# SwiGLU block product order, one-tile residual stream and start-up loads of the trunk kernel

A Trainium2 kernel in Tile, reviewed for correctness before it was run.

## The reference

~~~python
import jax, jax.numpy as jnp
from jax import lax
import numpy as np
D_MODEL = 1024
BATCH = 1
SEQ = 512
DEPTH = 2
CHUNK = 64
N_EVEN = (DEPTH + 1) // 2
N_ODD = DEPTH // 2
EPS = 1e-6
ROPE_THETA = 10000.0
GM_GROUPS = 4
GM_GROUP_DIM = 128
GM_WIDTH = GM_GROUPS * GM_GROUP_DIM
GM_BLOCK = 128
MLA_HEADS = 8
MLA_Q_RANK = 384
MLA_KV_RANK = 256
MLA_NOPE = 64
MLA_ROPE = 32
MLA_V = 64
MLA_QK = MLA_NOPE + MLA_ROPE
ATTN_BLOCK = 128
EVEN_IN = 2 * GM_WIDTH + MLA_Q_RANK + MLA_KV_RANK + MLA_ROPE
EVEN_MIX = GM_WIDTH + MLA_HEADS * MLA_V
RET_HEADS = 4
RET_QK = 256
RET_V = 512
ODD_IN = 2 * RET_HEADS * RET_QK + 2 * RET_HEADS * RET_V
ODD_MIX = RET_HEADS * RET_V
D_FF = -(-8 * D_MODEL // (3 * 256)) * 256
kernel_name = "hybrid_gmlp_mla_retention_trunk"
def rmsnorm(x, g):
    xf = x.astype(jnp.float32)
    y = xf * lax.rsqrt(jnp.mean(xf * xf, axis=-1, keepdims=True) + EPS)
    return (y * g.astype(jnp.float32)).astype(x.dtype)
def rope(x, pos):
    half = x.shape[-1] // 2
    inv = ROPE_THETA ** (-jnp.arange(half, dtype=jnp.float32) / half)
    ang = pos.astype(jnp.float32)[:, None] * inv[None, :]
    cos = jnp.cos(ang)[None, :, None, :]
    sin = jnp.sin(ang)[None, :, None, :]
    xf = x.astype(jnp.float32)
    x1, x2 = xf[..., :half], xf[..., half:]
    return jnp.concatenate([x1 * cos - x2 * sin, x2 * cos + x1 * sin], axis=-1).astype(x.dtype)
def spatial_gating(u, v, v_norm, w_s, b_s):
    B, S, _ = u.shape
    n = S // GM_BLOCK
    v = rmsnorm(v.reshape(B, S, GM_GROUPS, GM_GROUP_DIM), v_norm)
    cid = jnp.arange(GM_BLOCK) // CHUNK
    w = jnp.where((cid[None, :] <= cid[:, None])[None], w_s, 0)
    vb = v.reshape(B, n, GM_BLOCK, GM_GROUPS, GM_GROUP_DIM)
    s = jnp.einsum('gts,bnsgc->bntgc', w, vb) + b_s.T[:, :, None]
    ub = u.reshape(B, n, GM_BLOCK, GM_GROUPS, GM_GROUP_DIM)
    return (ub * s).reshape(B, S, GM_WIDTH)
def block_causal_attention(q, k, v):
    S = q.shape[1]
    scale = MLA_QK ** -0.5
    chunk_id = jnp.arange(S) // CHUNK
    outs = []
    for start in range(0, S, ATTN_BLOCK):
        end = start + ATTN_BLOCK
        s = jnp.einsum('bqhd,bkhd->bhqk', q[:, start:end], k[:, :end]).astype(jnp.float32) * scale
        mask = chunk_id[None, :end] <= chunk_id[start:end, None]
        p = jax.nn.softmax(jnp.where(mask, s, -jnp.inf), axis=-1).astype(v.dtype)
        outs.append(jnp.einsum('bhqk,bkhd->bqhd', p, v[:, :end]))
    return jnp.concatenate(outs, axis=1)
def mla(c_q, c_kv, k_pe, q_a_norm, w_uq, kv_a_norm, w_ukv, q_norm, k_norm, pos):
    B, S, _ = c_q.shape
    q = (rmsnorm(c_q, q_a_norm) @ w_uq).reshape(B, S, MLA_HEADS, MLA_QK)
    kv = (rmsnorm(c_kv, kv_a_norm) @ w_ukv).reshape(B, S, MLA_HEADS, MLA_NOPE + MLA_V)
    k = jnp.concatenate([kv[..., :MLA_NOPE],
                         jnp.broadcast_to(k_pe[:, :, None, :], (B, S, MLA_HEADS, MLA_ROPE))], axis=-1)
    v = kv[..., MLA_NOPE:]
    q = rmsnorm(q, q_norm)
    k = rmsnorm(k, k_norm)
    q = jnp.concatenate([q[..., :MLA_NOPE], rope(q[..., MLA_NOPE:], pos)], axis=-1)
    k = jnp.concatenate([k[..., :MLA_NOPE], rope(k[..., MLA_NOPE:], pos)], axis=-1)
    o = block_causal_attention(q, k, v)
    return o.reshape(B, S, MLA_HEADS * MLA_V)
def even_mixer(h, w_in, gm_v_norm, gm_w_s, gm_b_s, q_a_norm, w_uq, kv_a_norm, w_ukv,
               q_norm, k_norm, w_out, pos):
    z = h @ w_in
    o1 = GM_WIDTH
    o2 = 2 * GM_WIDTH
    o3 = o2 + MLA_Q_RANK
    o4 = o3 + MLA_KV_RANK
    u = jax.nn.gelu(z[..., :o1])
    v = jax.nn.gelu(z[..., o1:o2])
    a = spatial_gating(u, v, gm_v_norm, gm_w_s, gm_b_s)
    b = mla(z[..., o2:o3], z[..., o3:o4], z[..., o4:], q_a_norm, w_uq, kv_a_norm, w_ukv,
            q_norm, k_norm, pos)
    return jnp.concatenate([a, b], axis=-1) @ w_out
def retention(q, k, v):
    B, S, H, dk = q.shape
    dv = v.shape[-1]
    n = S // CHUNK
    lg = jnp.log(1.0 - 2.0 ** (-5.0 - jnp.arange(H, dtype=jnp.float32)))
    j = jnp.arange(CHUNK, dtype=jnp.float32)
    diff = j[:, None] - j[None, :]
    dmask = jnp.where(diff >= 0, jnp.exp(lg[:, None, None] * jnp.maximum(diff, 0.0)), 0.0)
    xi = jnp.exp(lg[:, None] * (j + 1.0))[None, :, :, None]
    zeta = jnp.exp(lg[:, None] * (CHUNK - 1.0 - j))[None, :, :, None]
    g_chunk = jnp.exp(lg * CHUNK)[None, :, None, None]
    def to_chunks(t):
        return t.astype(jnp.float32).reshape(B, n, CHUNK, H, -1).transpose(1, 0, 3, 2, 4)
    qc = to_chunks(q)
    kc = to_chunks(k) * (dk ** -0.5)
    vc = to_chunks(v)
    def step(state, inp):
        qi, ki, vi = inp
        a = jnp.einsum('bhjd,bhmd->bhjm', qi, ki) * dmask
        o = jnp.einsum('bhjm,bhme->bhje', a, vi) + jnp.einsum('bhjd,bhde->bhje', qi, state) * xi
        state = state * g_chunk + jnp.einsum('bhmd,bhme->bhde', ki * zeta, vi)
        return state, o
    state0 = jnp.zeros((B, H, dk, dv), jnp.float32)
    _, o = lax.scan(step, state0, (qc, kc, vc))
    return o.transpose(1, 0, 3, 2, 4).reshape(B, S, H, dv)
def odd_mixer(h, w_in, out_norm, w_out, pos):
    B, S, _ = h.shape
    nq = RET_HEADS * RET_QK
    nv = RET_HEADS * RET_V
    z = h @ w_in
    q = rope(z[..., :nq].reshape(B, S, RET_HEADS, RET_QK), pos)
    k = rope(z[..., nq:2 * nq].reshape(B, S, RET_HEADS, RET_QK), pos)
    v = z[..., 2 * nq:2 * nq + nv].reshape(B, S, RET_HEADS, RET_V)
    g = z[..., 2 * nq + nv:]
    o = rmsnorm(retention(q, k, v), out_norm)
    o = o.reshape(B, S, nv).astype(h.dtype) * jax.nn.silu(g)
    return o @ w_out
def swiglu(h, w_gate, w_up, w_down):
    return (jax.nn.silu(h @ w_gate) * (h @ w_up)) @ w_down
def setup_inputs(seed: int = 0) -> dict:
    key = jax.random.key(seed)
    ks = jax.random.split(key, 24)
    f32 = jnp.float32
    def w(k, shape, fan_in):
        return jax.random.normal(k, shape, f32) * (fan_in ** -0.5)
    def gain(k, shape):
        return 1.0 + 0.1 * jax.random.normal(k, shape, f32)
    return {
        "x": jax.random.normal(ks[0], (BATCH, SEQ, D_MODEL), f32),
        "norm_mix": gain(ks[1], (DEPTH, D_MODEL)),
        "norm_ffn": gain(ks[2], (DEPTH, D_MODEL)),
        "even_w_in": w(ks[3], (N_EVEN, D_MODEL, EVEN_IN), D_MODEL),
        "gm_v_norm": gain(ks[4], (N_EVEN, GM_GROUPS, GM_GROUP_DIM)),
        "gm_w_s": w(ks[5], (N_EVEN, GM_GROUPS, GM_BLOCK, GM_BLOCK), GM_BLOCK),
        "gm_b_s": gain(ks[6], (N_EVEN, GM_GROUPS, GM_BLOCK)),
        "mla_q_a_norm": gain(ks[7], (N_EVEN, MLA_Q_RANK)),
        "mla_w_uq": w(ks[8], (N_EVEN, MLA_Q_RANK, MLA_HEADS * MLA_QK), MLA_Q_RANK),
        "mla_kv_a_norm": gain(ks[9], (N_EVEN, MLA_KV_RANK)),
        "mla_w_ukv": w(ks[10], (N_EVEN, MLA_KV_RANK, MLA_HEADS * (MLA_NOPE + MLA_V)), MLA_KV_RANK),
        "mla_q_norm": gain(ks[11], (N_EVEN, MLA_QK)),
        "mla_k_norm": gain(ks[12], (N_EVEN, MLA_QK)),
        "even_w_out": w(ks[13], (N_EVEN, EVEN_MIX, D_MODEL), EVEN_MIX),
        "odd_w_in": w(ks[14], (N_ODD, D_MODEL, ODD_IN), D_MODEL),
        "ret_out_norm": gain(ks[15], (N_ODD, RET_HEADS, RET_V)),
        "odd_w_out": w(ks[16], (N_ODD, ODD_MIX, D_MODEL), ODD_MIX),
        "ffn_w_gate": w(ks[17], (DEPTH, D_MODEL, D_FF), D_MODEL),
        "ffn_w_up": w(ks[18], (DEPTH, D_MODEL, D_FF), D_MODEL),
        "ffn_w_down": w(ks[19], (DEPTH, D_FF, D_MODEL), D_FF),
    }
def reference(x, norm_mix, norm_ffn, even_w_in, gm_v_norm, gm_w_s, gm_b_s,
              mla_q_a_norm, mla_w_uq, mla_kv_a_norm, mla_w_ukv, mla_q_norm, mla_k_norm,
              even_w_out, odd_w_in, ret_out_norm, odd_w_out,
              ffn_w_gate, ffn_w_up, ffn_w_down):
    pos = jnp.arange(x.shape[1])
    for l in range(DEPTH):
        i = l // 2
        h = rmsnorm(x, norm_mix[l])
        if l % 2 == 0:
            mix = even_mixer(h, even_w_in[i], gm_v_norm[i], gm_w_s[i], gm_b_s[i],
                             mla_q_a_norm[i], mla_w_uq[i], mla_kv_a_norm[i], mla_w_ukv[i],
                             mla_q_norm[i], mla_k_norm[i], even_w_out[i], pos)
        else:
            mix = odd_mixer(h, odd_w_in[i], ret_out_norm[i], odd_w_out[i], pos)
        x = x + mix
        h = rmsnorm(x, norm_ffn[l])
        x = x + swiglu(h, ffn_w_gate[l], ffn_w_up[l], ffn_w_down[l])
    return x
_drawn_inputs = setup_inputs
def setup_inputs(seed=0):
    import zlib
    import numpy as np
    out = dict(_drawn_inputs(seed))
    spreads = {}
    factors = {'mla_q_a_norm': 5.007, 'mla_kv_a_norm': 3.423, 'mla_q_norm': 3.027, 'mla_k_norm': 4.822}
    for name, (base, spread) in spreads.items():
        noise = np.random.default_rng([zlib.crc32(name.encode()), seed]).standard_normal(out[name].shape)
        drawn = base * np.exp(spread * noise) if base else spread * noise
        out[name] = __import__('jax').numpy.asarray(drawn.astype(out[name].dtype))
    for name, factor in factors.items():
        out[name] = (out[name] * factor).astype(out[name].dtype)
    return out
~~~

## The kernel before

This version passed the check below.

Parts that the change does not touch are left out, as marked.

~~~python
from contextlib import ExitStack
import numpy as np
import concourse.bass as bass
import concourse.tile as tile
from concourse import mybir
from concourse._compat import with_exitstack
from concourse.masks import make_identity
F32 = mybir.dt.float32
F32R = mybir.dt.float32r
AF = mybir.ActivationFunctionType
ALU = mybir.AluOpType
AX = mybir.AxisListType
P = 128
D = 1024
S = 512
KD = D // P
NT = S // P
EPS = 1e-6
FF = 2816
MF = FF // P
H0 = 8
NOPE = 64
ROPE = 32
QK0 = 96
RH = 4
NEG = -1e30
PAIRS = MF // 2
FF_PARTS = ((0, 4), (4, 8), (8, 11))
def ffn_steps():
    steps = [("whole", 0)]
    for p0, p1 in FF_PARTS:
        for p in range(max(p0, 1), p1):
            if p == 1:
                steps.append(("A11", p))
            steps += [("S1", p), ("S2", p), ("A12", p), ("S3", p)]
            if p + 1 < PAIRS:
                steps.append(("A11", p + 1))
            steps += [("A22", p), ("S4", p)]
        steps.append(("down", (p0, p1)))
    return steps
def tape_spec():
    out = []
    c = lambda a, n: np.arange(a, a + n)
    def load(name, k0, nk, cols, streams=False):
        key = (name, k0, int(cols[0]))
        block = (key, [(name, k0 + k, cols) for k in range(nk)], streams)
        out.append((key, ("load", block), nk, len(cols)))
    for m in range(2):
        load("even_w_in", 0, 8, c(1408 + 128 * m, 128))
    for m in range(3):
        load("even_w_in", 0, 8, c(1024 + 128 * m, 128))
    for k in range(0, 8, 2):
        load("even_w_in", k, 2, c(512, 512), True)
    head = np.arange(8)[:, None] * 128
    load("mla_w_ukv", 0, 2, (head + np.arange(64)[None]).ravel(), True)
    load("mla_w_ukv", 0, 2, (head + 64 + np.arange(64)[None]).ravel(), True)
    for k in range(3):
        load("mla_w_uq", k, 1, c(0, 768), True)
    for m in range(4):
        load("even_w_in", 0, 8, c(128 * m, 128))
    for k in (0, 4):
        for m in range(4):
            load("even_w_out", k, 4, c(256 * m, 256))
    def ffn(layer):
        gate, up, down = (f"ffn_w_{n}{layer}" for n in ("gate", "up", "down"))
        def block(i, j, p):
            cols = c(256 * p + 128 * i, 128)
            pieces = [(w, 2 * k + j, cols) for k in range(KD // 2) for w in (gate, up)]
            return ((gate, p, i, j), pieces, False)
        for name, p in ffn_steps():
            key = (layer, p, name)
            if name == "whole":
                for m in (2 * p, 2 * p + 1):
                    for w in (gate, up):
                        load(w, 0, 8, c(128 * m, 128))
                continue
            if name == "down":
                k0, k1 = 2 * p[0], 2 * p[1]
                for m in range(8):
                    load(down, k0, k1 - k0, c(128 * m, 128))
                continue
            how = {
                "A11": ("load", block(0, 0, p)),
                "A12": ("load", block(0, 1, p)),
                "A22": ("load", block(1, 1, p)),
                "S1": ("sum", block(1, 0, p), block(1, 1, p)),
                "S3": ("sum", block(1, 0, p), block(0, 0, p)),
                "S2": ("add", (layer, p, "A11"), (layer, p, "S1")),
                "S4": ("add", (layer, p, "A12"), (layer, p, "S2")),
            }[name]
            out.append((key, how, KD // 2, 256))
    def odd_out(h):
        for m in range(4):
            load("odd_w_out", 4 * h, 4, c(256 * m, 256))
    ffn(0)
    for h in range(RH):
        for base in (0, 1024):
            for m in range(2):
                load("odd_w_in", 0, 8, c(base + 256 * h + 128 * m, 128))
        for k in range(0, 8, 2):
            load("odd_w_in", k, 2, c(2048 + 512 * h, 512), True)
        for m in range(4):
            load("odd_w_in", 0, 8, c(4096 + 512 * h + 128 * m, 128))
        if h:
            odd_out(h - 1)
# ... lines 106 to 116 left out
CHUNK = 1024
HALF = 256
SHORT = 64
# ... lines 120 to 131 left out
class Tape:
    DEPTH = 4
# ... lines 134 to 140 left out
    def load(self, pieces=1):
# ... lines 142 to 144 left out
        hi = self.parts.tile([P, CHUNK], F32R, name="w_hi")
        lo = self.parts.tile([P, CHUNK], F32R, name="w_lo")
# ... lines 147 to 149 left out
        else:
            t = self.raw.tile([P, CHUNK], F32, name="w_raw")
        self.raws[key] = t
        src = []
        if how[0] != "add":
            for b in how[1:]:
                at = self.begin[b[0]]
                src.append(self.wtape[at : at + P * w].rearrange("(p w) -> p w", p=P))
        for i in range(pieces):
            c = slice(i * w // pieces, (i + 1) * w // pieces)
            if src:
                nc.sync.dma_start(out=t[:, c], in_=src[0][:, c])
            for more in src[1:]:
                nc.gpsimd.dma_start(out=t[:, c], in_=more[:, c], accum_op=ALU.add)
            nc.scalar.copy(hi[:, c], t[:, c])
            nc.vector.tensor_tensor(
# ... lines 166 to 169 left out
    def next(self):
        if len(self.made) == self.at:
            self.load()
        got = self.made[self.at]
        self.made[self.at] = None
        self.at += 1
        return got
    def ahead(self):
        while len(self.made) < min(self.at + self.DEPTH, len(self.spec)):
            self.load()
@with_exitstack
def trunk_kernel(ctx: ExitStack, tc: tile.TileContext, a: dict, out: bass.AP):
    nc = tc.nc
    const = ctx.enter_context(tc.tile_pool(name="const", bufs=1))
    parts = ctx.enter_context(tc.tile_pool(name="parts", bufs=Tape.DEPTH))
    res = ctx.enter_context(tc.tile_pool(name="res", bufs=1))
    small = ctx.enter_context(tc.tile_pool(name="small", bufs=4))
    norm = ctx.enter_context(tc.tile_pool(name="norm", bufs=1))
    hres = ctx.enter_context(tc.tile_pool(name="hres", bufs=1))
    ps = ctx.enter_context(tc.tile_pool(name="ps", bufs=8, space=bass.MemoryType.PSUM))
    env = {}
    def new_tmp(stack, bufs=2):
        env["tmp"] = stack.enter_context(tc.tile_pool(name="tmp", bufs=bufs, reuse_waits="tile"))
    def tmp(shape, name, **kw):
        return env["tmp"].tile(shape, F32, name=name, **kw)
    def bank(name="bank"):
        return ps.tile([P, S], F32, name=name, tag="bank")
    tape = Tape(nc, parts, a["wtape"])
    def new_raw(stack, bufs):
        tape.raw = stack.enter_context(tc.tile_pool(name="raw", bufs=bufs))
    gains = const.tile([P, 4, KD], F32, name="gains")
    nc.scalar.dma_start(out=gains, in_=a["gains"])
    x = [res.tile([P, S], F32, name=f"x{k}") for k in range(KD)]
    ident = const.tile([P, P], F32, name="ident")
    make_identity(nc, ident)
    ones = const.tile([P, P], F32, name="ones")
    nc.vector.memset(ones, 1.0)
    mhalf = const.tile([P, 1], F32, name="mhalf")
    nc.vector.memset(mhalf, -0.5)
    table = const.tile([P, 1], F32, name="table")
    nc.scalar.activation(table, mhalf, AF.Square)
    warm = bank("warm")
    for _ in range(12):
        nc.tensor.matmul(warm[:, :P], ones, ones, start=True, stop=True)
    def f32(t):
        return t.bitcast(F32)
    def split(dst_hi, dst_lo, src):
        nc.scalar.copy(dst_hi, src)
        nc.vector.tensor_tensor(dst_lo, src, f32(dst_hi), op=ALU.subtract)
    def mm3(acc, stat, mov, start, stop, d=HALF):
        (sh, sl), (mh, ml) = stat, [turns(m, d) for m in mov]
        nc.tensor.matmul(acc, sh, mh, start=start, stop=False)
        nc.tensor.matmul(acc, sh, ml, start=False, stop=False)
        nc.tensor.matmul(acc, sl, mh, start=False, stop=stop)
    def rsqrt(r, v, count):
        nc.vector.tensor_scalar(r, v, 1.0 / count, EPS, op0=ALU.mult, op1=ALU.add)
        half = mhalf[:, None, :].to_broadcast(r.shape) if len(r.shape) == 3 else mhalf.to_broadcast(r.shape)
        nc.gpsimd.tensor_tensor(r, r, half, op=ALU.pow)
    class Norm:
        def __init__(self):
            self.acc = None
        def add(self, t):
            if self.acc is None:
                self.acc = norm.tile([P, S], F32, name="ssum", bufs=2)
                nc.scalar.activation(self.acc, t, AF.Square)
                return
            sq = norm.tile([P, S], F32, name="sq", bufs=2)
            nc.scalar.activation(sq, t, AF.Square)
            nc.vector.tensor_tensor(self.acc, self.acc, sq, op=ALU.add)
        def columns(self, count):
            acc = bank("ps_norm")
            for i in range(NT):
                cols = slice(i * P, (i + 1) * P)
                nc.tensor.transpose(acc[:, cols], self.acc[:, cols], ident)
            self.r = small.tile([P, NT], F32, name="rs_r4")
# ... lines 245 to 248 left out
        def rows(self, keep, name="R"):
            acc = bank("ps_norm")
            for i in range(NT):
                nc.tensor.matmul(
                    acc[:, i * P : (i + 1) * P],
                    self.r[:, i : i + 1].to_broadcast([P, P]),
                    ident,
                    start=True,
                    stop=True,
                    is_transpose=True,
                )
            r = keep.tile([P, S], F32, name=name)
            nc.scalar.copy(r, acc)
            return r
        def kept_columns(self, keep):
            r = keep.tile([P, NT], F32, name="rcol")
            nc.vector.tensor_copy(r, self.r[:, :NT])
            return r
    def h_tiles(k):
        return (
            hres.tile([P, S], F32R, name=f"h_hi{k}"),
            hres.tile([P, S], F32R, name=f"h_lo{k}"),
        )
    def scaled_parts(which, k):
        hi, lo = h_tiles(k)
        g = gains[:, which, k : k + 1]
# ... lines 275 to 279 left out
    def project(h, n=1, name="ps_mm", d=HALF):
        w = [tape.next() for _ in range(n)]
        accs = [bank(name) for _ in range(n)]
        nk = w[0][0].shape[1]
        for k in range(nk):
            for (hi, lo), acc in zip(w, accs):
                mm3(acc, (hi[:, k, :], lo[:, k, :]), h[k], k == 0, k == nk - 1, d)
        tape.ahead()
        return accs[0] if n == 1 else accs
    def project_tokens(h, nchunks, nk, hooks=()):
        accs = [bank("ps_tok") for _ in range(NT)]
        total = nchunks * nk
        for c in range(nchunks):
            hi, lo = tape.next()
            for i in range(NT):
                for k in range(nk):
# ... lines 296 to 298 left out
                    mm3(accs[i], (th[:, tok], tl[:, tok]), (hi[:, k, :], lo[:, k, :]), kk == 0, kk == total - 1, SHORT)
            tape.ahead()
            if c < len(hooks):
                hooks[c]()
        return accs
    def residual(k, acc):
        nc.vector.tensor_tensor(plain(x[k]), undone(acc), plain(x[k]), op=ALU.add)
    def out_part(y, between=(), late=True):
        for m in range(0, 4, 2):
            w = [tape.next(), tape.next()]
            accs = [[None, None] for _ in w]
            hook = between[m // 2] if m // 2 < len(between) else None
            def part(j, mm, ks):
                if accs[j][mm] is None:
                    accs[j][mm] = bank("ps_mm")
                hi, lo = w[j]
                cols = slice(mm * P, (mm + 1) * P)
                for k in ks:
                    mm3(accs[j][mm], (hi[:, k, cols], lo[:, k, cols]), y[k], k == 0, k == 3)
            four = [(j, mm) for j in range(2) for mm in range(2)]
            if late and m == 0:
                for j, mm in four[:2]:
                    part(j, mm, range(3))
                if hook:
                    hook()
                for j, mm in four[2:]:
                    part(j, mm, range(3))
            for j, mm in four:
                part(j, mm, [3] if late and m == 0 else range(4))
                if (j, mm) == four[0] and hook and not (late and m == 0):
                    hook()
                if (j, mm) == four[3]:
                    tape.ahead()
                yield 2 * (m + j) + mm, accs[j][mm]
    with ExitStack() as e:
        new_raw(e, 3)
        h = []
        for k in range(KD):
            nc.sync.dma_start(out=x[k], in_=a["xT"][k * P : (k + 1) * P, :])
            if k == 0:
                tape.load(pieces=4)
            h.append(scaled_parts(0, k))
        tape.load(pieces=2)
        tape.ahead()
        new_tmp(e)
        ev = e.enter_context(tc.tile_pool(name="ev", bufs=1, reuse_waits="tile"))
        early = e.enter_context(ExitStack())
        ea = early.enter_context(tc.tile_pool(name="ea", bufs=1, reuse_waits="tile"))
        ea2 = early.enter_context(tc.tile_pool(name="ea2", bufs=2, reuse_waits="tile"))
        ss = Norm()
        for k in range(KD):
            ss.add(x[k])
        vgain = ev.tile([P, 4], F32, name="vgain")
        cgain = ev.tile([P, 5], F32, name="cgain")
        qkg = ev.tile([P, 2, QK0], F32, name="qkg")
        rope0 = ea.tile([P, NT, 2, ROPE], F32, name="rope0")
        nc.gpsimd.dma_start(out=cgain, in_=a["lat_gT"])
        wk = ea.tile([P, KD, ROPE], F32, name="wk")
        nc.gpsimd.dma_start(out=wk, in_=a["kpe_w"])
        nc.gpsimd.dma_start(
            out=qkg, in_=a["qk_g"].rearrange("(o j) f -> o j f", o=1).broadcast_to([P, 2, QK0])
        )
        nc.gpsimd.dma_start(out=rope0, in_=a["rope0"])
        nc.gpsimd.dma_start(out=vgain, in_=a["gm_gT"])
        lat, latp = [], []
        def latent(acc):
            t = ea.tile([P, S], F32, name=f"lat{len(lat)}")
            nc.vector.tensor_tensor(plain(t), undone(acc), plain(R), op=ALU.mult)
            lat.append(t)
            return t
        def latent_parts(j, r):
            t = lat[j]
            hi = ea.tile([P, S], F32R, name=f"lat_hi{j}")
            lo = ea.tile([P, S], F32R, name=f"lat_lo{j}")
            nc.vector.scalar_tensor_tensor(
                t, t, cgain[:, j : j + 1], r, op0=ALU.mult, op1=ALU.mult
            )
            split(hi, lo, t)
            latp.append((hi, lo))
        kv_ss, q_ss = Norm(), Norm()
        accs = [project(h) for _ in range(3)]
        ss.columns(D)
        rcol = ss.kept_columns(ev)
        accs.append(project(h))
        R = ss.rows(norm)
        for acc in accs[:2]:
            kv_ss.add(latent(acc))
        q_ss.add(latent(accs[2]))
        q_ss.add(latent(accs[3]))
        q_ss.add(latent(project(h)))
        nc.vector.tensor_tensor(
            wk, wk, gains[:, 0, :, None].to_broadcast([P, KD, ROPE]), op=ALU.mult
        )
        acc = bank("ps_kpe")
        for k in range(KD):
            c = k % 4 * ROPE
            nc.tensor.matmul(acc[c : c + ROPE, :], wk[:, k, :], x[k], start=(k < 4), stop=(k >= 4))
        kpe_t = ea.tile([P, S], F32, name="kpe_t")
        nc.vector.tensor_tensor(kpe_t, acc, R, op=ALU.mult)
        fold = ea.tile([P, ROPE], F32, name="fold")
# ... lines 399 to 402 left out
        for j in range(2):
            t = rope0 if j == 1 else ea.tile([P, NT, 2, ROPE], F32, name="rope_q")
            g_half = qkg[:, j, NOPE:].rearrange("p (s f) -> p s f", s=2)
            over = lambda v, n: v.to_broadcast([P, NT, n])
            nc.gpsimd.tensor_tensor(t[:, :, 0, :], rope0[:, :, 0, :], over(qkg[:, j, None, NOPE:], ROPE), op=ALU.mult)
            nc.gpsimd.tensor_tensor(t[:, :, 1, :16], rope0[:, :, 1, :16], over(g_half[:, 1, None, :], 16), op=ALU.mult)
            nc.gpsimd.tensor_tensor(t[:, :, 1, 16:], rope0[:, :, 1, 16:], over(g_half[:, 0, None, :], 16), op=ALU.mult)
            ropes.append(t)
        def finish(norm_of, js):
            r = norm_of.rows(ea2, "Rl")
            for j in js:
                latent_parts(j, r)
# ... lines 415 to 419 left out
        )
        kpT = bank("ps_kpe")
        for i in range(NT):
            nc.tensor.matmul(
                kpT[:, i * ROPE : (i + 1) * ROPE],
                kpe_t[:, i * P : (i + 1) * P],
                fold,
                start=True,
                stop=True,
            )
        kpe = ea.tile([P, NT, ROPE], F32, name="kpe")
        nc.vector.tensor_copy(kpe, kpT[:, : NT * ROPE].rearrange("p (i f) -> p i f", i=NT))
        vn = []
        vsum = ev.tile([P, NT, 4], F32, name="vsum")
        for i, acc in enumerate(vacc):
            v = ev.tile([P, 4, P], F32, name=f"vn{i}")
# ... lines 436 to 450 left out
        def head_sums(src, dst, n):
            w = src.shape[1] * n
            sq = ea.tile([P, S], F32, name="sq_heads", bufs=2)
# ... lines 454 to 458 left out
        for i in range(NT):
            s1 = small.tile([P, 1], F32, name="s1")
            junk = tmp([P, ROPE], "junk")
            nc.scalar.activation(junk, kpe[:, i, :], AF.Square, accum_out=s1)
            kr = ea.tile([P, 1, ROPE], F32, name=f"kr{i}")
            rope_heads(kr, kpe[:, i : i + 1, :], ropes[1][:, i], 1)
            k_rope.append((s1, kr))
        for i, acc in enumerate(project_tokens(latp[:2], 1, 2)):
            acc = acc.rearrange("p (h f) -> p h f", h=H0)
            kk = ev.tile([P, H0, QK0], F32, name=f"kk{i}")
            sv = small.tile([P, 8], F32, name="rs_v")
# ... lines 470 to 476 left out
            nc.vector.tensor_copy(kk[:, :, NOPE:], kr.to_broadcast([P, H0, ROPE]))
            nc.gpsimd.tensor_tensor(
                kk, kk, sv[:, :, None].to_broadcast([P, H0, QK0]), op=ALU.mult
            )
            kheads.append(kk)
        vtok = []
        for i, acc in enumerate(project_tokens(latp[:2], 1, 2)):
            t = ev.tile([P, S], F32, name=f"vtok{i}")
            nc.scalar.copy(t, acc)
            vtok.append(t)
        rv = ev.tile([P, NT, 4], F32, name="rv")
        rsqrt(rv, vsum, P)
        for i in range(NT):
            nc.gpsimd.tensor_tensor(
                vn[i], vn[i], rv[:, i, :, None].to_broadcast([P, 4, P]), op=ALU.mult
            )
        qheads, q_accs = [], []
        qsum = ev.tile([P, NT, H0], F32, name="qsum")
        rq = ev.tile([P, NT, H0], F32, name="rq")
        qscale = ev.tile([P, 2, H0, NT], F32, name="qscale")
        w = [tape.next() for _ in range(3)]
        def query_products(i):
            tok = slice(i * P, (i + 1) * P)
            accs = []
            for j in range(2):
                acc = bank("ps_tok")[:, :384]
                for k in range(3):
                    th, tl = latp[2 + k]
# ... lines 505 to 509 left out
        def query_heads(i):
            qq = ev.tile([P, H0, QK0], F32, name=f"qq{i}")
# ... lines 512 to 522 left out
        for i in range(1, NT):
            query_products(i)
            if i == NT - 1:
                tape.ahead()
            query_heads(i - 1)
        query_heads(NT - 1)
        us = []
        def u_tile():
# ... lines 531 to 533 left out
            u = ev.tile([P, S], F32, name=f"u{len(us)}")
# ... lines 535 to 537 left out
        ev2 = e.enter_context(tc.tile_pool(name="ev2", bufs=2, reuse_waits="tile"))
        wsT = ev2.tile([P, 4, P], F32, name="wsT", bufs=1)
        bs = ev2.tile([P, 4, P], F32, name="bs", bufs=1)
        nc.gpsimd.dma_start(out=wsT, in_=a["gm_wT"])
        nc.gpsimd.dma_start(
            out=bs, in_=a["gm_b"].rearrange("(o g) t -> o g t", o=1).broadcast_to([P, 4, P])
        )
# ... lines 545 to 550 left out
        def gate(g, u):
            acc = bank("ps_gate")
            for i in range(NT):
                nc.tensor.matmul(
                    acc[:, i * P : (i + 1) * P], vn[i][:, g, :], wsT[:, g, :], start=True, stop=True
                )
            t = tmp([P, NT, P], "ge_s")
            nc.vector.scalar_tensor_tensor(
                t,
                acc.rearrange("p (i t) -> p i t", i=NT),
                vgain[:, g : g + 1],
                bs[:, None, g, :].to_broadcast([P, NT, P]),
                op0=ALU.mult,
# ... lines 564 to 569 left out
        def transposes(hd):
            got = []
            for src in (qheads, kheads):
                acc = bank("ps_tr")
                for i in range(NT):
                    nc.tensor.transpose(acc[:QK0, i * P : (i + 1) * P], src[i][:, hd, :], ident)
                t = ev2.tile([QK0, S], F32, name="qkT", bufs=4)
# ... lines 577 to 579 left out
        def scores(hd):
            qT, kT = qkT.pop(hd)
            mx = small.tile([P, NT], F32, name="mx")
            nm = small.tile([P, NT], F32, name="nm")
            sm = small.tile([P, NT], F32, name="sm")
            ri = small.tile([P, NT], F32, name="ri")
            accs = []
            for i in range(NT):
                n = (i + 1) * P
                acc = bank("ps_s")
                nc.tensor.matmul(acc[:, :n], qT[:, i * P : n], kT[:, :n], start=True, stop=True)
                nc.vector.memset(acc[:64, n - 64 : n], NEG)
                nc.vector.reduce_max(mx[:, i : i + 1], acc[:, :n], axis=AX.X)
                accs.append(acc)
            nc.vector.tensor_tensor(nm, mx, qscale[:, 1, hd, :], op=ALU.mult)
            p = ev2.tile([P, 10 * P], F32, name="prob")
# ... lines 596 to 612 left out
        BLOCKS = [(0, 0), (0, 1), (0, 2), (0, 3), (1, 1), (1, 2), (1, 3), (3, 3), (2, 2), (2, 3)]
        def probs_T(hd):
            p = probs.pop(hd)
            pt = ev2.tile([P, 10 * P], F32, name="pT", bufs=3)
            at = [0, 1, 3, 6]
            for b0 in (0, 4, 8):
                acc = bank("ps_tr")
                blocks = BLOCKS[b0 : b0 + 4]
                for n, (j, i) in enumerate(blocks):
# ... lines 622 to 626 left out
        def values(b):
            acc = bank("ps_o")
            for j in range(NT):
                n = BLOCKS.index((j, j)) * P
# ... lines 631 to 676 left out
    def ffn(h, ss, which):
        with ExitStack() as e:
            new_raw(e, 7)
            fp = e.enter_context(tc.tile_pool(name="fp", bufs=1, reuse_waits="tile"))
            fp2 = e.enter_context(tc.tile_pool(name="fp2", bufs=2, reuse_waits="tile"))
            q = S // 2
            act = {}
            stands = {n: [] for n in ("A11", "A12", "S4", "S1", "S2", "S3", "A22")}
            def wide():
                return fp2.tile([P, 2 * S], F32, name="J", bufs=4)
            def sums(k):
                f = wide()
                for j in range(2):
                    nc.scalar.activation(
# ... lines 691 to 695 left out
                b11, b12, b21, b22 = (f[:, i * q : (i + 1) * q] for i in range(4))
                t = wide()
                t1, t2, t3, t4 = (t[:, i * q : (i + 1) * q] for i in range(4))
                nc.vector.tensor_tensor(t1, b11, b12, op=ALU.subtract)
# ... lines 700 to 702 left out
                hi = fp.tile([P, 4 * q], F32R, name=f"t_hi{k}")
                lo = fp.tile([P, 4 * q], F32R, name=f"t_lo{k}")
                split(hi, lo, t)
                for i, n in enumerate(("S1", "S2", "S3", "A22")):
                    stands[n].append([v[:, i * q : (i + 1) * q] for v in (hi, lo)])
                for n, j, i in (("A11", 0, 0), ("A12", 1, 0), ("S4", 1, 1)):
                    stands[n].append([v[:, i * q : (i + 1) * q] for v in h[2 * k + j]])
            def products(acc, name, start):
                hi, lo = tape.next()
                for k in range(KD // 2):
                    mh, ml = (turns(v, q // 2) for v in stands[name][k])
                    for f in range(2):
                        o = acc[:, f * q : (f + 1) * q]
                        cols = slice(f * P, (f + 1) * P)
                        for n, (s, m) in enumerate(((hi, mh), (hi, ml), (lo, mh))):
                            nc.tensor.matmul(
# ... lines 719 to 721 left out
                                start=start and k + f + n == 0,
                                stop=k == KD // 2 - 1 and n == 2,
                                skip_group_check=True,
                            )
            def finish(m, g, u, own):
                t = fp2.tile([P, S], F32, name="t")
# ... lines 728 to 730 left out
                hi = fp.tile([P, S], F32R, name=f"a_hi{m % 8}")
                lo = fp.tile([P, S], F32R, name=f"a_lo{m % 8}")
# ... lines 733 to 736 left out
            def side(t, i):
                t = t.rearrange("p (f t) -> p f t", f=2)[:, :, i * q : (i + 1) * q]
                return t.rearrange("p f (j d) -> p f j d", j=2)
            def take(t, i, acc, sign=1.0):
                nc.scalar.activation(side(t, i), in_psum(acc), AF.Identity, scale=sign)
            def add(t, i, acc, op=ALU.add):
                nc.vector.tensor_tensor(side(t, i), side(t, i), in_psum(acc), op=op)
            def down(p0, p1):
                ks = list(range(2 * p0, 2 * p1))
                ks[-2:] = ks[:-3:-1]
                for m in range(0, KD, 2):
                    accs, w = [bank("ps_mm"), bank("ps_mm")], [None, None]
                    def part(j, ks):
                        hi, lo = w[j]
                        for k in ks:
                            i = k - 2 * p0
                            mm3(accs[j], (hi[:, i, :], lo[:, i, :]), act[k], i == 0, k == 2 * p1 - 2)
                    if m == 0:
                        w = [tape.next(), tape.next()]
                        for some in (ks[:-2], ks[-2:]):
                            for j in range(2):
                                part(j, some)
                        tape.ahead()
                    for j in range(2):
                        if m:
                            w[j] = tape.next()
                            part(j, ks)
                            tape.ahead()
                        t = fp2.tile([P, S], F32, name="t")
                        nc.vector.tensor_tensor(plain(t), undone(accs[j]), plain(R), op=ALU.mult)
                        nc.vector.tensor_tensor(x[m + j], x[m + j], t, op=ALU.add)
                        yield m + j
            whole = [project(h, 2)]
            ss.columns(D)
            for k in range(2):
                sums(k)
            whole.append(project(h, 2))
            for k in range(2, 4):
                sums(k)
            own = lambda t: t
            for name, p in ffn_steps():
                if name == "A11":
                    xs, rows = bank("ps_x"), [wide(), None]
                    products(xs, name, True)
                    take(rows[0], 0, xs)
                    following = (xs, rows)
                    if p == 1:
                        R = ss.rows(norm)
                        for m in range(2):
                            finish(m, undone(whole[m][0]), undone(whole[m][1]), plain)
                if name == "S1":
                    xs, rows = following
                    vs = bank("ps_v")
                    products(vs, name, True)
                if name == "S2":
                    products(xs, name, False)
                    take(rows[0], 1, xs)
                if name == "A12":
                    ws = bank("ps_w")
                    products(ws, name, True)
                    add(rows[0], 0, ws)
                if name == "S3":
                    products(xs, name, False)
                    rows[1] = wide()
                    take(rows[1], 1, xs, -1.0)
                    add(rows[1], 1, vs, ALU.subtract)
                    here = (xs, rows)
                if name == "A22":
                    xs, rows = here
                    products(xs, name, False)
                    take(rows[1], 0, xs, -1.0)
                    finish(2 * p + 1, rows[1][:, :S], rows[1][:, S:], own)
                if name == "S4":
                    products(vs, name, False)
                    add(rows[0], 1, vs)
                    finish(2 * p, rows[0][:, :S], rows[0][:, S:], own)
                if name == "down":
                    last = p[1] == PAIRS
                    for m in down(*p):
                        if last:
                            yield m
                elif name != "whole":
                    tape.ahead()
    h = [scaled_parts(2, k) for k in range(KD)]
    h2 = []
    ss2 = None
    for k in ffn(h, ss, 2):
        ss2 = ss2 or Norm()
        h2.append(scaled_parts(1, k))
        ss2.add(x[k])
    h, ss = h2, ss2
    with ExitStack() as e:
        new_raw(e, 3)
        new_tmp(e)
        od = e.enter_context(tc.tile_pool(name="od", bufs=1, reuse_waits="tile"))
        cs = od.tile([P, 2, S], F32, name="cs")
        nc.gpsimd.dma_start(out=cs, in_=a["rope1"])
        decay = od.tile([P, RH, S], F32, name="decay")
        nc.gpsimd.dma_start(out=decay, in_=a["decay"])
        og = od.tile([P, RH, 4], F32, name="og")
        nc.gpsimd.dma_start(out=og, in_=a["ret_gT"])
        def parts_tile(name, n=S):
            return (od.tile([P, n], F32R, name=name + "_hi"), od.tile([P, n], F32R, name=name + "_lo"))
# ... lines 840 to 857 left out
        for hd in range(RH):
# ... lines 859 to 866 left out
            if hd == 0:
                R = ss.rows(norm)
                R_turns = od.tile([P, S], F32, name="R_turns")
# ... lines 870 to 877 left out
            for i, acc in enumerate(project_tokens(h, 4, 2)):
                if i == NT - 1:
                    v_last = od.tile([P, S], F32, name="v_last")
# ... lines 881 to 888 left out
            last = slice(S - P, S)
            acc = bank("ps_s")
            for d in range(2):
                nc.tensor.matmul(acc[:, :P], k[d][2][:, last], q[d][2][:, last], start=(d == 0), stop=(d == 1))
            att_last = od.tile([P, P], F32, name="att_last")
            nc.vector.tensor_tensor(att_last, acc[:, :P], decay[:, hd, :P], op=ALU.mult)
            att = []
            for j in range(NT - 1):
                n = S - j * P
                acc = bank("ps_s")
                cols = slice(j * P, (j + 1) * P)
                for d in range(2):
# ... lines 901 to 916 left out
            for d in range(4):
# ... lines 918 to 920 left out
                g = od.tile([P, S], F32, name=f"g{d}")
# ... lines 922 to 924 left out
            for d in range(4):
                acc = bank("ps_o")
                cols = slice(d * P, (d + 1) * P)
                for j in range(NT - 1):
                    mm3(acc[:, j * P :], [t[:, cols] for t in v[j]], att[j], j == 0, False, SHORT)
                nc.tensor.matmul(acc[:, last], v_last[:, cols], turns(att_last, SHORT), start=False, stop=True)
                so.add(acc)
                nc.vector.scalar_tensor_tensor(
# ... lines 933 to 935 left out
            def gated():
                Ro = so.rows(od, "Ro")
                for d in range(4):
                    g = tmp([P, S], "w", bufs=8)
# ... lines 940 to 952 left out
        for k, acc in out_part(prev):
            residual(k, acc)
            h2.append(scaled_parts(3, k))
            ss.add(x[k])
    for m in ffn(h2, ss, 3):
        nc.sync.dma_start(out=out[m * P : (m + 1) * P, :], in_=x[m])
def _constants():
    f = np.float32
    def tables(half):
        e = (-np.arange(half, dtype=f) / f(half)).astype(np.float64)
        ang = np.arange(S, dtype=f)[:, None] * (10000.0**e).astype(f)[None]
        ang = ang.astype(np.float64)
        return np.cos(ang).astype(f), np.sin(ang).astype(f)
    c, s = tables(ROPE // 2)
    rope0 = np.stack([np.concatenate([c, c], 1), np.concatenate([-s, s], 1)], 1)
    rope0 = rope0.reshape(NT, P, 2, ROPE).transpose(1, 0, 2, 3)
    c, s = tables(128)
    rope1 = np.stack([c.T, s.T], 1)
    diff = np.arange(S)[None, :] - np.arange(P)[:, None]
    gamma = 1.0 - 2.0 ** (-5.0 - np.arange(RH))
    decay = np.where(diff[:, None, :] >= 0, gamma[None, :, None] ** np.maximum(diff, 0)[:, None, :], 0.0) / 16.0
    return {
        "rope0": np.ascontiguousarray(rope0, f),
        "rope1": np.ascontiguousarray(rope1, f),
        "decay": np.ascontiguousarray(decay, f),
    }
def kernel(**inputs):
    import concourse.bacc as _bacc
    from concourse.bass_utils import run_bass_kernel_spmd as _run
    w = {k: np.asarray(v) for k, v in inputs.items()}
    mats = {k: w[k][0] for k in ("even_w_in", "mla_w_ukv", "mla_w_uq", "even_w_out", "odd_w_in", "odd_w_out")}
    for l in range(2):
        for k in ("ffn_w_gate", "ffn_w_up", "ffn_w_down"):
            mats[f"{k}{l}"] = w[k][l]
    pieces = []
    for (_, block, streams), _ in tape_blocks().values():
        tiles = []
        for name, k, cols in block:
            if streams:
                cols = cols.reshape(-1, 64, 2).transpose(0, 2, 1).ravel()
            tiles.append(mats[name][k * P : (k + 1) * P][:, cols])
        pieces.append(np.concatenate(tiles, 1).ravel())
    col = lambda v: np.asarray(v).reshape(-1, P).T
    arrays = {
        "wtape": np.concatenate(pieces),
        "xT": np.ascontiguousarray(w["x"][0].T),
        "gains": np.stack([col(v) for v in (*w["norm_mix"], *w["norm_ffn"])], 1),
        "gm_wT": w["gm_w_s"][0].transpose(2, 0, 1),
        "gm_b": w["gm_b_s"][0],
        "kpe_w": w["even_w_in"][0][:, 1664:].reshape(KD, P, ROPE).transpose(1, 0, 2),
        "gm_gT": w["gm_v_norm"][0].T,
        "lat_gT": np.concatenate([col(w["mla_kv_a_norm"][0]), col(w["mla_q_a_norm"][0])], 1),
        "qk_g": np.stack([w["mla_q_norm"][0], w["mla_k_norm"][0]]),
        "ret_gT": w["ret_out_norm"][0].reshape(RH, 4, P).transpose(2, 0, 1),
        **_constants(),
    }
    nc = _bacc.Bacc("TRN2", target_bir_lowering=False, num_devices=1)
    feed, aps = {}, {}
    for name, v in arrays.items():
        v = np.ascontiguousarray(v)
        feed[f"in_{name}"] = v
        aps[name] = nc.dram_tensor(f"in_{name}", v.shape, mybir.dt.from_np(v.dtype), kind="ExternalInput").ap()
    o = nc.dram_tensor("out_T", (D, S), F32, kind="ExternalOutput").ap()
    with tile.TileContext(nc) as tc:
        trunk_kernel(tc, aps, o)
    r = _run(nc, [feed], core_ids=[0])
    got = r.results[0]["out_T"]
    return np.ascontiguousarray(got.T).reshape(1, S, D)
~~~

## The change

The change moves the `A12` product of each Strassen-Winograd pair one pair earlier, next to that pair's `A11`. The weight sums `S1`..`S4` then have more matmul work ahead of them to hide their loads and additions. The residual stream becomes one tile `x_all` that five DMAs, three of them larger than before, fill from a partition-major copy of the input. The first weight is split in two pieces instead of four, and the small constants are loaded through the sync queue instead of GpSimd, which also issues the accumulating weight DMAs.

~~~diff
--- before.py
+++ after.py
@@ -26,17 +26,14 @@
 NEG = -1e30
 PAIRS = MF // 2
 FF_PARTS = ((0, 4), (4, 8), (8, 11))
 def ffn_steps():
-    steps = [("whole", 0)]
+    steps = [("whole", 0), ("A11", 1), ("A12", 1)]
     for p0, p1 in FF_PARTS:
         for p in range(max(p0, 1), p1):
-            if p == 1:
-                steps.append(("A11", p))
-            steps += [("S1", p), ("S2", p), ("A12", p), ("S3", p)]
-            if p + 1 < PAIRS:
-                steps.append(("A11", p + 1))
-            steps += [("A22", p), ("S4", p)]
+            following = [(n, p + 1) for n in ("A11", "A12") if p + 1 < PAIRS]
+            steps += [("S1", p), ("S2", p), *following[:1], ("S3", p)]
+            steps += [*following[1:], ("A22", p), ("S4", p)]
         steps.append(("down", (p0, p1)))
     return steps
 def tape_spec():
     out = []
@@ -198,9 +195,10 @@
     def new_raw(stack, bufs):
         tape.raw = stack.enter_context(tc.tile_pool(name="raw", bufs=bufs))
     gains = const.tile([P, 4, KD], F32, name="gains")
     nc.scalar.dma_start(out=gains, in_=a["gains"])
-    x = [res.tile([P, S], F32, name=f"x{k}") for k in range(KD)]
+    x_all = res.tile([P, KD, S], F32, name="x")
+    x = [x_all[:, k, :] for k in range(KD)]
     ident = const.tile([P, P], F32, name="ident")
     make_identity(nc, ident)
     ones = const.tile([P, P], F32, name="ones")
     nc.vector.memset(ones, 1.0)
@@ -332,13 +330,14 @@
                 yield 2 * (m + j) + mm, accs[j][mm]
     with ExitStack() as e:
         new_raw(e, 3)
         h = []
-        for k in range(KD):
-            nc.sync.dma_start(out=x[k], in_=a["xT"][k * P : (k + 1) * P, :])
-            if k == 0:
-                tape.load(pieces=4)
-            h.append(scaled_parts(0, k))
+        for k0, k1 in ((0, 1), (1, 2), (2, 4), (4, 6), (6, 8)):
+            nc.sync.dma_start(out=x_all[:, k0:k1, :], in_=a["xP"][:, k0:k1, :])
+            if k0 == 0:
+                tape.load(pieces=2)
+            for k in range(k0, k1):
+                h.append(scaled_parts(0, k))
         tape.load(pieces=2)
         tape.ahead()
         new_tmp(e)
         ev = e.enter_context(tc.tile_pool(name="ev", bufs=1, reuse_waits="tile"))
@@ -351,16 +350,16 @@
         vgain = ev.tile([P, 4], F32, name="vgain")
         cgain = ev.tile([P, 5], F32, name="cgain")
         qkg = ev.tile([P, 2, QK0], F32, name="qkg")
         rope0 = ea.tile([P, NT, 2, ROPE], F32, name="rope0")
-        nc.gpsimd.dma_start(out=cgain, in_=a["lat_gT"])
+        nc.sync.dma_start(out=cgain, in_=a["lat_gT"])
         wk = ea.tile([P, KD, ROPE], F32, name="wk")
-        nc.gpsimd.dma_start(out=wk, in_=a["kpe_w"])
-        nc.gpsimd.dma_start(
+        nc.sync.dma_start(out=wk, in_=a["kpe_w"])
+        nc.sync.dma_start(
             out=qkg, in_=a["qk_g"].rearrange("(o j) f -> o j f", o=1).broadcast_to([P, 2, QK0])
         )
-        nc.gpsimd.dma_start(out=rope0, in_=a["rope0"])
-        nc.gpsimd.dma_start(out=vgain, in_=a["gm_gT"])
+        nc.sync.dma_start(out=rope0, in_=a["rope0"])
+        nc.sync.dma_start(out=vgain, in_=a["gm_gT"])
         lat, latp = [], []
         def latent(acc):
             t = ea.tile([P, S], F32, name=f"lat{len(lat)}")
             nc.vector.tensor_tensor(plain(t), undone(acc), plain(R), op=ALU.mult)
@@ -775,12 +774,11 @@
                 sums(k)
             own = lambda t: t
             for name, p in ffn_steps():
                 if name == "A11":
-                    xs, rows = bank("ps_x"), [wide(), None]
-                    products(xs, name, True)
-                    take(rows[0], 0, xs)
-                    following = (xs, rows)
+                    following = (bank("ps_x"), [wide(), None])
+                    products(following[0], name, True)
+                    take(following[1][0], 0, following[0])
                     if p == 1:
                         R = ss.rows(norm)
                         for m in range(2):
                             finish(m, undone(whole[m][0]), undone(whole[m][1]), plain)
@@ -793,17 +791,15 @@
                     take(rows[0], 1, xs)
                 if name == "A12":
                     ws = bank("ps_w")
                     products(ws, name, True)
-                    add(rows[0], 0, ws)
+                    add(following[1][0], 0, ws)
                 if name == "S3":
                     products(xs, name, False)
                     rows[1] = wide()
                     take(rows[1], 1, xs, -1.0)
                     add(rows[1], 1, vs, ALU.subtract)
-                    here = (xs, rows)
                 if name == "A22":
-                    xs, rows = here
                     products(xs, name, False)
                     take(rows[1], 0, xs, -1.0)
                     finish(2 * p + 1, rows[1][:, :S], rows[1][:, S:], own)
                 if name == "S4":
@@ -994,9 +990,9 @@
         pieces.append(np.concatenate(tiles, 1).ravel())
     col = lambda v: np.asarray(v).reshape(-1, P).T
     arrays = {
         "wtape": np.concatenate(pieces),
-        "xT": np.ascontiguousarray(w["x"][0].T),
+        "xP": w["x"][0].T.reshape(KD, P, S).transpose(1, 0, 2),
         "gains": np.stack([col(v) for v in (*w["norm_mix"], *w["norm_ffn"])], 1),
         "gm_wT": w["gm_w_s"][0].transpose(2, 0, 1),
         "gm_b": w["gm_b_s"][0],
         "kpe_w": w["even_w_in"][0][:, 1664:].reshape(KD, P, ROPE).transpose(1, 0, 2),
~~~

## The check

The check is the build for the chip, then a run in the instruction-level simulator with its race detector on. The run must end, and the outputs must be finite and agree with the reference within bounds. The ways it can end:

A. it passes
B. a data race: two accesses to the same memory (SBUF, PSUM or DRAM) that nothing orders, a PSUM bank conflict among them
C. a semaphore race: a wait that different increments can meet, or an increment or clear that is not ordered with a wait and can change what the wait sees
D. deadlock or hang: instructions wait on each other for ever, whether the build finds the cycle, the simulator stops, or the run times out
E. NaN or inf turns up in an output or on the way
F. wrong values: finite, but they differ from the reference by more than the check allows
G. a read of memory that was never written or still holds another tile's data, or an access out of bounds
H. the build refuses the kernel: no space, an operand or instruction that the hardware rules do not allow, or a check of the builder such as low-precision accumulation
I. the chip stops the program with an error

## The review, before the run

**Raw weight slots (least trust).** `S2` adds the raw tiles of `A11` and `S1`, and `S4` adds those of `A12` and `S2`, so raw tiles outlive their own split. `else: t = self.raw.tile(...)` shows that an "add" takes no `w_raw` slot; lines 147-149 are hidden, so an in-place addition is inferred.

In the new order `A11 p` is followed by S3 p-1, A12 p, A22 p-1, S1 p, A11 p+1, S3 p, A12 p+1 and A22 p before `S4 p` reads its tile. That is nine allocations against `new_raw(e, 7)`. A strict ring of seven would deadlock across `down`.

The old order already rules out a ring. `A11 4` was loaded before `A22 3` and the eight loads of `down`, and was read after `S1 4`, ten allocations later, yet that version passed. Slots come from a free pool, so only live tiles count. At `A22 p` these are A11 p, A12 p, A11 p+1, A12 p+1 and A22 p, plus S3 p in transit: six of seven. Across `down`, A11 and A12 of the next pair are held and five slots remain. Apart from the held `A11` and `A12` tiles, every release depends only on earlier work.

**Raw pool change.** After the last `tape.ahead()` before each FFN exactly the four "whole" tiles are made ahead, all in the old pool. `A11 1` and `A12 1` are loaded after the first `project(h, 2)`, already in the new pool, so no later sum reads a tile of a closed pool.

**Tape order.** `tape_spec` and the consumer loop both iterate `ffn_steps()`. Each product takes one `tape.next()`, and `DEPTH = 4` matches the `w_hi`/`w_lo` slots. The layout of `wtape` is reordered, but addresses come from `self.begin[b[0]]`.

**Which pair each step touches.** `xs, rows = following` is executed only in `S1`. `A11 p+1` no longer rebinds `xs` or `rows`, so `S3 p`, `A22 p` and `S4 p` keep pair p, and dropping `here` is sound. `A12 p+1` adds to `following[1][0]`, which `A11 p+1` created. For pair 1, `A11`, `A12`, `S1` follow in that order. Pair 10 has no successor and still uses its own `following`. `R` is set at `("A11", 1)`, before any `finish`.

**Arithmetic.** Side 0 of `rows[0]` still gets `take(A11)` and then `add(A12)`. `xs` accumulates A11, S2, S3, A22. `vs` is subtracted after S1 only and added after S4. The sums are unchanged.

**PSUM.** At the start there are four `whole` banks, `ps_x` and `ps_norm`: six of eight. `finish` drains the `whole` banks before `ps_w` is needed. In steady state `xs`, `vs`, the next `xs` and `ws` make four. Each bank has one `start`, on its first matmul, so reads between accumulations behave as before.

**SBUF tiles.** `J` has four slots; rows0 p, rows0 p+1 and rows1 p are three. `a_hi{m % 8}` is safe because the early `A11 4` and `A12 4` call no `finish` before `down` has read activations 0..7.

**x_all.** Its size is the same 16 KiB per partition. `xP[p,k,s] = xT[128k+p, s]` is right, and `np.ascontiguousarray` follows. The ranges (0,1), (1,2), (2,4), (4,6), (6,8) cover all eight slices. `x[k]` is a [P, S] slice; slices and `rearrange` on them are used elsewhere in the kernel. Tile tracks the accesses, and an imprecise overlap would only add waits.

**Moved DMAs.** They are plain float32 copies with no cast or accumulation, so they need nothing specific to GpSimd; the Trainium skill's "DMA: Bandwidth & Descriptors" lets a source repeat, which covers `qkg`. Their destinations are fresh tiles. `wk` and `rope0` are modified later behind tracked dependencies. The accumulating weight DMA stays on GpSimd.

**First load.** `pieces=2` gives two 512-column halves that cover all of `w_hi` and `w_lo`.

The remaining doubt is hidden code: the "add" branch of `Tape.load`, and `plain` applied to a slice.

A 0.88, B 0.02, C 0.01, D 0.03, E 0.005, F 0.02, G 0.01, H 0.02, I 0.005

Forecast: A

## The result

The version passed the check. It also gave the right result on a Trainium2 chip.

## An earlier try

An earlier version of this change read memory that it had not written, or went out of bounds:

~~~text
RuntimeError: Attempt to read data for sbuf tensor J_2420 (id: 397) accessed memory that's potentially conflicting with
  - J_2247 (line 685, id: 370)
~~~

From that version to this one:

~~~diff
--- before.py
+++ after.py
@@ -769,22 +769,21 @@
             ss.columns(D)
             for k in range(2):
                 sums(k)
             whole.append(project(h, 2))
             for k in range(2, 4):
                 sums(k)
             own = lambda t: t
             for name, p in ffn_steps():
                 if name == "A11":
-                    xs, rows = bank("ps_x"), [wide(), None]
-                    products(xs, name, True)
-                    take(rows[0], 0, xs)
-                    following = (xs, rows)
+                    following = (bank("ps_x"), [wide(), None])
+                    products(following[0], name, True)
+                    take(following[1][0], 0, following[0])
                     if p == 1:
                         R = ss.rows(norm)
                         for m in range(2):
                             finish(m, undone(whole[m][0]), undone(whole[m][1]), plain)
                 if name == "S1":
                     xs, rows = following
                     vs = bank("ps_v")
                     products(vs, name, True)
                 if name == "S2":
@@ -793,21 +792,19 @@
                 if name == "A12":
                     ws = bank("ps_w")
                     products(ws, name, True)
                     add(following[1][0], 0, ws)
                 if name == "S3":
                     products(xs, name, False)
                     rows[1] = wide()
                     take(rows[1], 1, xs, -1.0)
                     add(rows[1], 1, vs, ALU.subtract)
-                    here = (xs, rows)
                 if name == "A22":
-                    xs, rows = here
                     products(xs, name, False)
                     take(rows[1], 0, xs, -1.0)
                     finish(2 * p + 1, rows[1][:, :S], rows[1][:, S:], own)
                 if name == "S4":
                     products(vs, name, False)
                     add(rows[0], 1, vs)
                     finish(2 * p, rows[0][:, :S], rows[0][:, S:], own)
                 if name == "down":
                     last = p[1] == PAIRS
~~~

## Which parts matter

Each of these was run through the same check:

- the change without its part at lines 30 to 38 (from `steps = [("whole", 0)]`) of the kernel before: passed the check

## Why

**Pair bookkeeping in the FFN loop.** This is where the earlier try failed. The new order is `S1 p`, `S2 p`, `A11 p+1`, `S3 p`, `A12 p+1`, `A22 p`, `S4 p`, so `A11 p+1` now stands between `S2 p` and `S3 p`.

The earlier try kept `xs, rows = bank("ps_x"), [wide(), None]` in the `A11` step. Traced for pair 1:

- `A11 2` rebound both names to pair 2, and `S3 1` accumulated into pair 2's bank.
- `here = (xs, rows)` then saved pair 2, so `xs, rows = here` at `A22 1` restored the wrong pair.
- `S4 1` ran `add(rows[0], 1, vs)` on pair 2's first tile. Only side 0 of that tile had been written, by `A11` and `A12`. Side 1 should get its first value from `take(rows[0], 1, xs)` in `S2 2`, which comes later.

The bytes of side 1 still belonged to an earlier `J` tile, which fits the message naming two `J` tensors. The message does not name the reading instruction. That it is this `add` comes from the trace.

In the old order `A11 p+1` came after `S3 p`, so `here` saved the right pair in time. The reorder moved the rebinding ahead of the save.

**What keeps it right now.** Of the pair names, `A11` writes only `following`, and `xs, rows = following` stands only in `S1`. From `S1 p` to `S4 p` the names therefore mean pair p. `add(following[1][0], 0, ws)` reaches the pair that the latest `A11` opened.

In the old order `A12 p` also comes before `A11 p+1`, so the new binding is right under both orders. The run without the part at lines 30 to 38, which keeps the old step list, passed and agrees. Had `A12` kept `rows[0]`, pair 1's `A12` would meet an unbound `rows`, since it now precedes the first `S1` (not run).

**Raw weight slots.** For an inner pair with no `down` in between, nine raw tiles are taken from `A11 p` to `A22 p`, before `S4 p`, against `new_raw(e, 7)`. The old order already kept `A11 4` across `A22 3`, eight `down` loads and `S1 4`, and it passed. Slots are therefore not held as a strict ring. By the review's count six of seven are live at the peak. The pass shows that the need fits. The exact peak depends on lines that are left out.

**Tape order.** `tape_spec` and the consumer both walk `ffn_steps()`. A second, hand-written order in either that came to differ could hand products the wrong weights and give finite, wrong values (not run).

**PSUM.** In `products`, `start=start and k + f + n == 0` starts a bank only once. Its second half begins without a start and relies on cleared written-bits, which the Trainium skill's "PSUM — Partial Sum Buffer" describes. `take` reads a partial sum between two products of one accumulation group; the same page allows that if it is synchronised. The change leaves both alone.

**Residual tile and loads.** `x = [x_all[:, k, :] for k in range(KD)]` makes each `x[k]` one slice, and `transpose(1, 0, 2)` puts row `128k + p` at partition p, slice k. The five ranges cover slices 0 to 7. The moved constants are plain float32 copies into fresh tiles.

**Not settled.** No run isolates `x_all`, `xP`, the two-piece first load or the move to the sync queue. They are shown only to work together. No run times the gain.

## On a chip

The result states that this version also gave the right result on a Trainium2 chip, so nothing about its values stays open for that run. It reports no timing, so whether the earlier `A12` and the larger loads save time is not shown. It is also not stated how often the chip run was repeated.

## The review in hindsight

The forecast was right. The step that decided it was "Which pair each step touches": it noted that `xs, rows = following` is executed only in `S1`, that `A11 p+1` no longer rebinds `xs` or `rows`, and that dropping `here` is therefore sound. The earlier try failed at exactly that rebinding, and the two hunks between it and this version are the ones that the paragraph examines.

One weak point is the emphasis. The review gave least trust to the raw weight slots. It treated the pair names as one check among many and did not say what would follow if they were wrong. Moving `A11 p+1` ahead of `S3 p` makes the old `here = (xs, rows)` save the wrong pair. The tile then read has only side 0 written, which points at letter G. The review's low G of 0.01 was right for the version under review, where that rebinding is gone.

The slot argument itself was well made. It used the old order, known to pass, to exclude a strict ring of seven. It also said that the in-place addition was inferred.

## What to carry to other kernels

When steps of a software pipeline are reordered, list every name that a step rebinds and check which iteration each later step then sees. A save-and-restore pair such as `here` is valid only while the save comes before the rebinding. Let a look-ahead step write only its own name, and adopt that name in one place; the runs above passed with either step order once this was done. For a tile written in parts, check that the part read next belongs to the tile whose writer has already run.
